# A change to a kernel

A Trainium2 kernel in raw Bass. Each change is traced through the code before it is run; then its result is given, and at the end why.

## The inputs

From the reference program:

~~~python
D_MODEL = 2048
BATCH = 1
SEQ = 256
DEPTH = 1
DEC_BATCH = 8
DEC_SEQ = 8
PAST_LEN = 256
PAGE_SIZE = 128
N_HEADS = 16
HEAD_DIM = D_MODEL // N_HEADS
KV_HEADS = 4
Q_PER_KV = N_HEADS // KV_HEADS
IDX_HEADS = 16
IDX_DIM = 64
TOPK_MAX = 256
Q_BLOCK = 64
N_BUCKETS = 32
MAX_DISTANCE = 128
HG_EXPAND = 128
HG_HEADS = D_MODEL // HG_EXPAND
HG_DK = HG_EXPAND
HG_DV = D_MODEL // HG_HEADS
HG_CHUNK = 32
MEM_LEN = 256
X_HEADS = 4
X_HEAD_DIM = D_MODEL // X_HEADS
D_FF = 11 * D_MODEL // 4
CONV_W = 3
EPS = 1e-6
A_WIDTH = N_HEADS * HEAD_DIM
KV_WIDTH = KV_HEADS * HEAD_DIM
B_WIDTH = HG_HEADS * HG_DV
HG_KWIDTH = HG_HEADS * HG_DK
MERGE_WIDTH = A_WIDTH
MIX_SIZES = (A_WIDTH, KV_WIDTH, KV_WIDTH, IDX_HEADS * IDX_DIM, IDX_HEADS, IDX_DIM,
             HG_KWIDTH, HG_KWIDTH, B_WIDTH, B_WIDTH, MERGE_WIDTH, MERGE_WIDTH)
MIX_WIDTH = sum(MIX_SIZES)
kernel_name = 'hybrid_dsa_hgrn2_memxattn_convffn_step'
~~~

The reference program's inputs, by name, type and shape:

~~~text
x_prompt: float32 [1, 256, 2048]
x_sample: float32 [8, 8, 2048]
mem_prompt: float32 [1, 256, 2048]
cache_k: float32 [1, 20, 128, 4, 128]
cache_v: float32 [1, 20, 128, 4, 128]
cache_idx_k: float32 [1, 20, 128, 64]
cache_mem_k: float32 [1, 8, 256, 4, 512]
cache_mem_v: float32 [1, 8, 256, 4, 512]
state_hgrn: float32 [1, 8, 16, 128, 128]
state_conv: float32 [1, 8, 2, 5632]
page_table: int32 [8, 2]
rel_bias: float32 [32, 16]
hg_lb: float32 [2, 2048]
g_pre_mix: float32 [1, 2048]
w_in: float32 [1, 2048, 16464]
hg_norm: float32 [1, 2048]
w_out: float32 [1, 2048, 2048]
g_post_mix: float32 [1, 2048]
g_pre_x: float32 [1, 2048]
g_mem: float32 [1, 2048]
w_xq: float32 [1, 2048, 2048]
w_xk: float32 [1, 2048, 2048]
w_xv: float32 [1, 2048, 2048]
w_xo: float32 [1, 2048, 2048]
g_post_x: float32 [1, 2048]
g_pre_ffn: float32 [1, 2048]
w_up: float32 [1, 2048, 11264]
conv_w: float32 [1, 3, 5632]
conv_b: float32 [1, 5632]
w_down: float32 [1, 5632, 2048]
g_post_ffn: float32 [1, 2048]
~~~

## The kernel

This version passes the check below. Parts that the changes do not touch are left out, as marked.

~~~python
import math
from contextlib import ExitStack
import numpy as np
import concourse.bass as bass
from concourse import mybir
FP32 = mybir.dt.float32
FP32R = mybir.dt.float32r
I32 = mybir.dt.int32
ALU = mybir.AluOpType
ACT = mybir.ActivationFunctionType
AX = mybir.AxisListType
P = 128
D = 2048
KD = D // P
SEQ = 256
DB, DT = 8, 8
NS = DB * DT
T = SEQ + NS
# ... lines 19 to 55 left out
CONST = {}
_at = 0
for _name, _cols in (("ident", 128), ("ones", 128), ("level", 6 * 32), ("blocks", 128), ("room", 960), ("causal", 512),
                     ("causal_new", 8), ("other_seq", 64), ("dist", NDIST), ("heads_of", 128),
                     ("w_place", 512), ("spread", 1024), ("scan_keep", T), ("seq_of", 8)):
    CONST[_name] = (_at, _cols)
    _at += _cols
NCONST = _at
def shape_constants():
    c = np.zeros((P, NCONST), np.float32)
    def put(name, a):
        o, n = CONST[name]
        a = np.asarray(a, np.float32).reshape(a.shape[0], n)
        c[:a.shape[0], o:o + n] = a
    put("ident", np.eye(P))
# ... lines 71 to 81 left out
    row = np.arange(NS)
# ... lines 83 to 92 left out
    seq, tok = np.arange(NS) // DT, np.arange(NS) % DT
    put("w_place", (np.arange(DB)[None, :, None] == seq[None, None]) & ((r % 8)[:, None, None] == tok[None, None]))
    put("spread", (seq[:, None, None] == np.arange(DB)[None, :, None]) & (tok[:, None, None] == (r % 8)[None, None]))
# ... lines 96 to 118 left out
def hybrid_layer(nc, A, O, const_dram):
    ctx = ExitStack()
    with ctx:
# ... lines 122 to 126 left out
        h_at = ring_at + 4 * R * KD * P
        hT = ctx.enter_context(nc.sbuf_tensor("h", [P, KD, T], FP32))[:]
        arena_at = h_at + 4 * KD * T
# ... lines 130 to 146 left out
        def alias(name, offset, *shape):
            return nc.alloc_sbuf_tensor_at(name, [P] + list(shape), FP32R, offset=offset)[:]
        h_lo = alias("h_low", h_at, KD, T)
        w_lo = alias("w_low", ring_at, R, KD, P)
        SPLIT_AT = ARENA - KD * T - 2 * KD * P
        x_hi = alias("x_high", arena_at + 4 * SPLIT_AT, KD, T)
        w_hi = alias("w_high", arena_at + 4 * (SPLIT_AT + KD * T), 2, KD, P)
        def bank(i, n=1):
            return psum[:, 512 * i:512 * (i + n)]
        consts = take(NCONST)
        def const(name, rows=P):
            o, n = CONST[name]
            return consts[0:rows, o:o + n]
        ident, ones = const("ident"), const("ones")
        level, blocks = const("level"), const("blocks")
        causal = const("causal").rearrange("p (a k) -> p a k", a=2)
# ... lines 163 to 179 left out
        zq_lo = alias("zq_low", arena_at + 4 * top[0], KD, T)
        zq = take(KD, T)
        MIX = top[0]
        x_raw = arena[:, MIX + 1024:MIX + 1024 + KD * T].rearrange("p (k t) -> p k t", t=T)
# ... lines 184 to 186 left out
        sel_s = take(T)
        key_out = take(3, 512)
        ik_out = take(3, IDX)
        m_lo = alias("m_low", arena_at + 4 * top[0], KD, MEM)
# ... lines 191 to 195 left out
        w_ik_lo = alias("w_index_low", arena_at + 4 * C0, KD, 80)
        w_ik_hi = alias("w_index_high", arena_at + 4 * top[0], KD, 80)
# ... lines 198 to 213 left out
        w_sel = take(DB, NS)
# ... lines 215 to 226 left out
        m_hi = alias("m_high", arena_at + 4 * M_HI, KD, MEM)
# ... lines 228 to 236 left out
        top[0] = CONST["causal"][0]
# ... lines 238 to 240 left out
        assert top[0] <= CONST["spread"][0]
        top[0] = BASE
        x_rows = take(3, D)
        m_rows = take(2, D)
        junk = hT.rearrange("p a b -> p (a b)")[:, 0:D]
        junk_m = zq.rearrange("p a b -> p (a b)")[:, 0:D]
        top[0] = MIX
# ... lines 248 to 250 left out
        vh = take(3, P)
# ... lines 252 to 255 left out
        a_T = take(3, P)
        eb = take(T)
        qb = take(T)
        ke = take(T)
        keN = take(3, P)
        s1 = take(P)
        s2 = take(P)
        v_m = take(DB, P)
        s_new = take(DB, P)
        gate = take(3, T)
        hgr = take(T)
        osq = take(T)
        o_n = take(T)
        o_r = take(T)
        oz = sqbuf[:, 0, 0:P]
        vf = o_n
        pcol = take(2, 3)
        assert top[0] <= SPLIT_AT
        top[0] = CONST["causal"][0]
        s_old = take(2, DB, P)
        f_e = take(T)
        qz = take(2 * (P + DT))
        qz_cols = qz.rearrange("p (h x) -> p h x", h=2)[:, :, 0:P].rearrange("p h (i c) -> p h i c", c=32)[:, :, :, 0:DT]
        assert top[0] <= CONST["scan_keep"][0]
        top[0] = BASE
        qx = take(KD, T)
        top[0] = MIX + KD * T
        kx = take(2, 2, D)
        assert top[0] <= SPLIT_AT
        kx_slot = [kx[:, 0], kx[:, 1],
                   hT.rearrange("p a b -> p (a b)")[:, 0:2 * D].rearrange("p (m d) -> p m d", m=2)]
        top[0] = CONST["level"][0]
        kxT = take(3, XH, MEM)
        px = take(2, MEM)
        smx2 = take(10, 4)
        assert top[0] <= NCONST
        top[0] = MIX
        qm = take(2, KD, 4 * 32)
        kx_slot.append(qm.rearrange("p a b c -> p (a b c)").rearrange("p (m d) -> p m d", m=2))
        oS = take(2, 512)
        assert top[0] <= MIX + KD * T
        kx_slot.append(arena[:, SPLIT_AT + KD * T:SPLIT_AT + KD * T + 2 * D].rearrange("p (m d) -> p m d", m=2))
        top[0] = SPLIT_AT
        pxm = take(2, 4, 2 * P)
        pp = take(2, XH, MEM)
        ppT = take(2, 2 * SEQ)
        assert top[0] <= SPLIT_AT + KD * T
        top[0] = BASE
        yT = take(FT, T)
        top[0] = BASE + 3 * D
        conv_rows = take(FF)
        assert top[0] <= BASE + FT * T
        top[0] = CONST["level"][0]
        conv_old = take(FT, 16)
        wd_hi = alias("w_down_high", arena_at + 4 * top[0], 2, DOWN_K, P)
        assert top[0] + 2 * DOWN_K * P <= NCONST
        top[0] = BASE + FT * T
        conv_new = take(FT, 18)
        part = DOWN_K * T
        y_hi = [alias("y_high0", arena_at + 4 * X_AT, DOWN_K, T)] + [alias(f"y_high{j}", arena_at + 4 * (top[0] + i * part), DOWN_K, T) for j, i in ((1, 1), (2, 0), (3, 2))]
        y_lo = [alias(f"y_low{j}", arena_at + 4 * (BASE + j * part), DOWN_K, T) for j in range(R)]
# ... lines 317 to 326 left out
        y_rows = take(3, D)
        S = {n: sem(n) for n in """
# ... lines 329 to 331 left out
            idx_zero iw_evac idx_mm idx_free page_T page_evac dup_ready iqs_ready sidx_mm sidx_relu sidx_sum selected
# ... lines 333 to 342 left out
        N = type("Semaphores", (), S)
# ... lines 344 to 351 left out
        V_ITEM = [(1, 64), (2, 64), (3, 48), (4, 32), (1, 80), (2, 80), (3, 64), (1, 96)]
        V_AT, P_AT = [1, 2, 3, 4, 9, 14, 19, 20], [5, 10, 15, 21]
        P_OUT = [n + 1 + (n >= 4) + (n >= 14) for n in range(KD)]
        def chunk_bank(c):
            return 2 + 2 * (c % 3) if c < XD * DB else 2
# ... lines 357 to 361 left out
        B_HG = 64
        B_OUT = B_HG + 6 * NHG
# ... lines 364 to 376 left out
        TOK = [(0, P), (P, P), (SEQ, NS)]
# ... lines 378 to 393 left out
        row_of_token = ident.rearrange("p (i h t) -> p h i t", h=4, t=DT)[:, 0:2]
# ... lines 395 to 399 left out
        def _(sp):
# ... lines 401 to 428 left out
            with sp.Fori(0, NHG // 2) as it:
                for e in range(2):
                    for g, col in enumerate((O_HF, O_HQ, O_HI, O_HG, O_GA, O_GB)):
                        n = 6 * e + g
                        slab(it * 12 + B_HG + n, n % R, w_in[:, :, ds(it * (2 * P) + col + e * P, P)])
# ... lines 434 to 443 left out
            def kx_load(i, src):
                slot, _ = kx_item(i)
                sp.dma_start(kx_slot[slot], src).then_inc(kx_loaded[slot], 16)
# ... lines 447 to 459 left out
            for b in (0, 2, 1, 3, 4, 5, 6, 7):
# ... lines 461 to 466 left out
                slot, _ = V_ITEM[b]
                sp.dma_start(kx_slot[slot], mem_v[b]).then_inc(kx_loaded[slot], 16)
# ... lines 469 to 488 left out
            for q in range(4):
# ... lines 490 to 495 left out
                sp.dma_start(O["y_sample"].rearrange("b t d -> (b t) d")[:, c], y_rows[0:NS, 2, c]).then_inc(N.final_sent, 16)
            sp.wait_ge(N.final_sent, 160)
        @block.tensor
        def _(pe):
            mm, tr = nc.tensor.matmul, nc.tensor.transpose
# ... lines 501 to 555 left out
            def chunk_waits(ready, at, per=1):
                return lambda q: pe.wait_ge(ready, at + per * (q + 1))
# ... lines 558 to 571 left out
            def rows_T(m):
                rows = TOK[m][1]
                pe.wait_ge(rows_loaded[m], 16)
                for q in range(4):
# ... lines 576 to 578 left out
                    for c in range(4):
                        f = 4 * q + c
                        last = tr(bank(2 + i % 6)[:, c * rows:(c + 1) * rows], x_rows[0:rows, m, f * P:(f + 1) * P],
                                  ident[0:rows, 0:rows])
# ... lines 583 to 588 left out
            for g, rows in enumerate(PAR_ROWS):
                last = tr(bank(0)[:, g * P:g * P + rows], par_rows[0:rows, g, :], ident[0:rows, 0:rows])
# ... lines 591 to 614 left out
            def memory_T(groups):
                pe.wait_ge(N.rows_act, KD + 2)
                for g in groups:
                    if g >= 4:
                        pe.wait_ge(N.m_evac, g - 3)
                    for c in range(2):
                        for m in range(2):
                            at, f = (2 * c + m) * P, 2 * g + c
                            last = tr(bank(3 + g % 4)[:, at:at + P], m_rows[:, m, f * P:(f + 1) * P], ident)
# ... lines 624 to 632 left out
            def index_weights():
                pe.wait_ge(N.ik_evac, 3)
                pe.wait_ge(N.setup_evac, 2)
                for m in range(2):
                    tr(bank(7)[:, m * H:(m + 1) * H], iwT[0:H, m * P:(m + 1) * P], ident[0:H, 0:H])
                mm(bank(7)[:, 64:64 + NS], const("heads_of", H), iwT[0:H, SEQ:T], start=True, stop=True)\
# ... lines 639 to 650 left out
            def values_T(j):
# ... lines 652 to 656 left out
                for m, (t0, rows) in enumerate(TOK):
                    last = tr(bank(7)[0:rows, m * P:(m + 1) * P], vT[:, j, t0:t0 + rows], ident)
                last.then_inc(N.v_T, 1)
            def index_pages():
                pe.wait_ge(N.idx_free, 16)
                pe.wait_ge(N.dup_ready, 1)
                for i in range(4):
                    for q in range(4):
                        last = tr(bank(2 + i)[:, q * P:(q + 1) * P], ik_dup[:, 4 * i + q].rearrange("p a d -> p (a d)"),
                                  ident)
# ... lines 667 to 675 left out
            def sample_sum(b):
                pe.wait_ge(N.sidx_relu, b + 1)
                mm(bank(2)[0:NS, 0:L_S], w_sel[:, b], relu_s[:, b % 2], start=b == 0, stop=b == DB - 1)\
                    .then_inc(N.sidx_sum, 1)
            def keys_out():
                for m, (t0, rows) in enumerate(TOK):
                    for h in range(KVH):
                        last = tr(bank(3 + m)[0:rows, h * P:(h + 1) * P], kT[:, h, t0:t0 + rows], ident)
                    last.then_inc(N.out_T, 1)
                for m, (t0, rows) in enumerate(TOK):
                    last = tr(bank(6)[0:rows, m * IDX:(m + 1) * IDX], ikd[0:IDX, t0:t0 + rows], ident[0:IDX, 0:IDX])
                last.then_inc(N.out_T, 1)
            for n in range(2, B_K):
                tile(n)
                if n == 6:
                    pe.wait_ge(N.rel_loaded, 16)
                    pe.wait_ge(N.const_loaded, 16)
                    mm(bank(7)[0:H, 0:NDIST], rel_sb[0:NB, :], const("dist", NB), start=True, stop=True)\
# ... lines 694 to 719 left out
            def memory_slab(n):
# ... lines 721 to 728 left out
                for k in range(R):
                    for m in (m_hi, m_lo):
                        for mt in range(2):
                            mm(bank(mt), m[:, R * j + k, mt * P:(mt + 1) * P], hi[:, k],
                               start=j == 0 and k == 0 and m is m_hi, stop=False)
                pe.wait_ge(N.slab_lo, B_MEM - B_SPLIT + n + 1)
                for k in range(R):
                    for mt in range(2):
                        last = mm(bank(mt), m_hi[:, R * j + k, mt * P:(mt + 1) * P], lo[:, k],
# ... lines 738 to 745 left out
            def prob_T(u):
                pe.wait_ge(N.s_prob, u + 1)
                if u >= 2:
                    pe.wait_ge(N.p_evac, u - 1)
                for i in range(3):
                    last = tr(bank(4 + u % 2)[:, i * P:(i + 1) * P], prob[:, u % 2, i * P:(i + 1) * P], ident)
                last.then_inc(N.p_T, 1)
            def weigh(u):
                pe.wait_ge(N.p_evac, u + 1)
                if u >= 2:
                    pe.wait_ge(N.o_evac, u - 1)
                o, c = bank(6 + u % 2), slice(u // QPK * P, (u // QPK + 1) * P)
                mm(o[:, 0:SEQ], vN[:, 0, c], probT[:, u % 2, 0:SEQ], start=True, stop=False)
                mm(o[:, P:SEQ], vN[:, 1, c], probT[:, u % 2, SEQ:384], start=False, stop=True).then_inc(N.pv_mm, 1)
            def page_T(b):
                pe.wait_ge(k_loaded[b % 2], 32 * (b // 2 + 1))
                pe.wait_ge(N.s_read, H)
                if b:
                    pe.wait_ge(N.kt_evac, 2 * b)
                for i in range(2):
                    for hh in range(2):
                        for pg in range(NPG):
                            h = 2 * i + hh
                            last = tr(bank(2 + i)[:, (2 * hh + pg) * P:(2 * hh + pg + 1) * P],
                                      k_page[:, b % 2, pg, h * P:(h + 1) * P], ident)
                    last.then_inc(N.kt_T, 1)
            def sample_attention(b):
                pe.wait_ge(N.b_staged, b + 1)
                pe.wait_ge(N.kt_evac, 2 * b + 2)
                pe.wait_ge(N.s_read, b + H)
                pe.wait_ge(N.p_evac, H)
                s = bank(4)
                mm(s[:, 0:T], const("spread", NS)[:, b * P:(b + 1) * P], sel_s[0:NS, :], start=True, stop=False,
                   skip_group_check=True)
                for h in range(KVH):
                    q4 = q_b[:, b % 2, 4 * h:4 * h + 4, :].rearrange("p g t -> p (g t)")
                    mm(s[32 * h:32 * h + 32, 0:PAST], q4, ktp[:, h, :], start=False, stop=False, skip_group_check=True)
                    last = mm(s[32 * h:32 * h + 32, PAST:T], q4, kT[:, h, SEQ:T], start=False, stop=True,
                              skip_group_check=True)
                last.then_inc(N.s_mm, 1)
            def sample_T(b):
                pe.wait_ge(N.s_prob, H + b + 1)
                pe.wait_ge(N.p_evac, H + b)
                for i in range(2):
                    tr(bank(5)[:, i * P:(i + 1) * P], prob[:, b % 2, i * P:(i + 1) * P], ident)
                tr(bank(5)[0:NS, 2 * P:3 * P], prob[:, b % 2, PAST:T], ident).then_inc(N.p_T, 1)
            def sample_weigh(b):
                pe.wait_ge(N.p_evac, H + b + 1)
                pe.wait_ge(N.o_evac, H)
                pe.wait_ge(N.o_rows, b)
                pe.wait_ge(v_loaded[b % 2], 32 * (b // 2 + 1))
                for pg in range(NPG):
                    for h in range(KVH):
                        mm(bank(6)[32 * h:32 * h + 32, 0:P], probT[:, b % 2, pg * P + 32 * h:pg * P + 32 * h + 32],
                           v_page[:, b % 2, pg, h * P:(h + 1) * P], start=pg == 0, stop=False, skip_group_check=True)
                for h in range(KVH):
                    last = mm(bank(6)[32 * h:32 * h + 32, 0:P], probT[0:NS, b % 2, 2 * P + 32 * h:2 * P + 32 * h + 32],
                              vN[0:NS, 2, h * P:(h + 1) * P], start=False, stop=True, skip_group_check=True)
                last.then_inc(N.pv_mm, 1)
            def sample_turn(b):
                pe.wait_ge(N.o_rows, b + 1)
                pe.wait_ge(N.o_evac, H + b)
                tr(bank(7)[:, 0:P], o_rows, ident).then_inc(N.pv_mm, 1)
# ... lines 809 to 840 left out
            def head(it, e, last_head=False):
                k1 = it * 2 + e + 1
                def tile(g):
                    n = 6 * e + g
                    pe.wait_ge(N.bank_free, it * 12 + B_HG + n + FREE - 1)
                    return n % R, it * 12 + B_HG - B_SPLIT + n + 1
# ... lines 847 to 874 left out
                pe.wait_ge(N.bank_free, it * 12 + B_HG + 6 * e + 3 + FREE)
                for m, (t0, rows) in enumerate(TOK):
                    last = tr(bank(7)[0:rows, m * P:(m + 1) * P], vf[:, t0:t0 + rows], ident)
# ... lines 878 to 880 left out
                for b in range(2):
                    for g, l, at, w in ((0, 6, 224, 64), (1, 6, 224, 64), (2, 5, 192, 32), (0, 5, 192, 32)):
                        s0 = b * P + 32 * g
                        t0 = b * P + 64 if l == 6 else s0 + 32
                        mm(bank(2 + b)[32 * g:32 * g + 32, at:at + w], lev[:, l, s0:s0 + 32], levq[:, l, t0:t0 + w],
                           start=True, stop=True, skip_group_check=True)
                    last = fine_levels(bank(2 + b), 6, range(4 * b, 4 * b + 4))
                last.then_inc(N.a_mm, 1)
                fine_levels(bank(6), 4, range(8, 10)).then_inc(N.a_mm, 1)
                pe.wait_ge(N.v_evac, KVH + k1)
                for m, (t0, rows) in enumerate(TOK):
                    last = tr(bank(7)[0:rows, m * P:(m + 1) * P], ke[:, t0:t0 + rows], ident)
                last.then_inc(N.ke_T, 1)
                project_one(5)
                def states():
                    pe.wait_ge(N.keN_ready, k1)
                    mm(bank(4)[:, 0:P], keN[:, 0], vh[:, 0], start=True, stop=True).then_inc(N.s1_mm, 1)
                    mm(bank(5)[:, 0:P], keN[:, 1], vh[:, 1], start=True, stop=True)
                    pe.wait_ge(N.vm_ready, k1)
                    for i in range(2):
                        r = slice(32 * i, 32 * i + 32)
                        last = mm(bank(2 + i)[:, 0:512], keN[r, 2], v_m[r, 4 * i:4 * i + 4, :], start=True, stop=True)
                    last.then_inc(N.st_mm, 1)
                    pe.wait_ge(sold_loaded[e], it * 16 + 16)
                    for hf in range(2):
                        for i in range(4):
                            last = mm(bank(7)[32 * i:32 * i + 32, 0:P], qz[:, P * hf + 32 * i:P * hf + 32 * i + 32],
                                      s_old[:, e, 4 * hf + i], start=hf == 0, stop=hf == 1, skip_group_check=True)
                    last.then_inc(N.st_mm, 1)
                def outputs():
                    o = bank(6)
                    mm(o[:, 0:P], vh[:, 0], a_T[:, 0], start=True, stop=True)
                    mm(o[:, P:SEQ], vh[:, 1], a_T[:, 1], start=True, stop=False)
                    pe.wait_ge(N.s1_ready, 2 * k1 - 1)
                    mm(o[:, P:SEQ], s1, qb[:, P:SEQ], start=False, stop=True)
                    mm(o[:, SEQ:T], vh[0:NS, 2], a_T[0:NS, 2, 0:NS], start=True, stop=False)
                    pe.wait_ge(N.s1_ready, 2 * k1)
                    mm(o[:, SEQ:T], oz, row_of_token, start=False, stop=True).then_inc(N.o_mm, 1)
                pe.wait_ge(N.aT_ready, k1)
                if last_head:
                    states()
                    outputs()
                else:
                    project_around(6, states, outputs)
                pe.wait_ge(N.osq_ready, k1)
                mm(bank(7)[:, 0:T], ones, osq, start=True, stop=True).then_inc(N.ss_mm, 1)
            pe.wait_ge(N.kt_evac, 2 * DB)
            by_chunks(B_HG, 1, h_lo, lambda q: pe.wait_ge(rows_loaded[q], 32), lambda q: None, b0=3)
            for it in range(NHG // 2 - 1):
                head(it, 0)
                head(it, 1)
            head(NHG // 2 - 1, 0)
            head(NHG // 2 - 1, 1, last_head=True)
            def norm_sums(i):
                pe.wait_ge(N.sq_added, (KD - 1) * (i + 1))
                for b in (2, 3):
                    mm(bank(b)[:, 0:T], ones, sqacc, start=True, stop=False)
                pe.wait_ge(N.n_sq, 5 * i + 1)
                for b in (2, 3):
                    mm(bank(b)[:, 0:T], ones, sqbuf[:, 1], start=False, stop=True).then_inc(N.n_mm, 1)
            def first_tiles(s0, i, in_hi, tiles):
                n0 = s0 - B_SPLIT
                def high(j, f):
                    mm(bank(j)[:, 0:T], w_hi[:, j, f, :], x_hi[:, f, :], start=f == 0, stop=False)
                def low_weights(j, f, stop=False):
# ... lines 946 to 979 left out
                three_products(3, n0 + 4, h_lo, N.h_low, KD * (i + 1), b=7).then_inc(N.slab_used, 1)
                for j in range(R):
                    pe.wait_ge(N.bank_free, s0 + FREE + (j + 1 if j < 2 else R + j - 1))
                    three_products(j, R + n0 + j + 1, h_lo, N.h_low, KD * (i + 1)).then_inc(N.slab_used, 1)
                last_pass = tiles // R - 1
                with pe.Fori(2, last_pass) as it:
                    for j in range(R):
                        pe.wait_ge(N.bank_free, it * R + s0 + j + FREE - 1)
                        three_products(j, it * R + n0 + j + 1, h_lo, N.h_low, KD * (i + 1)).then_inc(N.slab_used, 1)
                for j in range(R):
                    closes = i == 1 and j == R - 1
                    pe.wait_ge(N.bank_free, last_pass * R + s0 + j + FREE - 1)
                    three_products(j, last_pass * R + n0 + j + 1, h_lo, N.h_low, KD * (i + 1), chunks=closes,
                                   read=N.x_read if closes else None).then_inc(N.slab_used, 1)
            project_split(B_OUT, 16, zq_lo, N.in_lo, 8)
            norm_sums(0)
            first_tiles(B_XQ, 0, IN_XQ, 16)
            pe.wait_ge(N.bank_free, B_XQ + KD + FREE)
            def chunk_T(c):
                i, dt = c // XD, c % XD
                slot, loaded = kx_item(i)
                if dt == 0:
                    pe.wait_ge(kx_loaded[slot], loaded)
                if c >= 3:
                    pe.wait_ge(N.kx_edve, chunk_before(c))
                    pe.wait_ge(N.kx_eact, chunk_before(c))
                for x in range(XH):
                    for mt in range(2):
                        at = (x % 2) * MEM + mt * P
                        last = tr(bank(chunk_bank(c) + x // 2)[:, at:at + P],
                                  kx_slot[slot][:, mt, x * 512 + dt * P:x * 512 + (dt + 1) * P], ident)
                last.then_inc(N.kx_T, 1)
            def chunk_scores(c):
                b, dt = c // XD, c % XD
                pe.wait_ge(N.kx_edve, c + 1)
                pe.wait_ge(N.kx_eact, c + 1)
                if b < DB:
                    g, e = b // 4, b % 4
                    for x in range(XH):
                        last = mm(bank(g)[32 * x:32 * x + 32, 0:MEM], qm[:, g, 4 * x + dt, 32 * e:32 * e + 32],
                                  kxT[:, c % 3, x], start=e == 0 and dt == 0, stop=e == 3 and dt == XD - 1,
                                  skip_group_check=True)
                else:
                    for qt in range(2):
                        for x in range(XH):
                            last = mm(bank(4 + 2 * qt + x // 2)[:, (x % 2) * MEM:(x % 2 + 1) * MEM],
                                      qx[:, 4 * x + dt, qt * P:(qt + 1) * P], kxT[:, c % 3, x],
                                      start=dt == 0 and x % 2 == 0, stop=dt == XD - 1, skip_group_check=True)
                last.then_inc(N.sx_mm, 1)
            chunk_T(0)
            chunk_T(1)
            pe.wait_ge(N.qm_ready, DB)
            for c in range(0, XD * DB - 2, 2):
                chunk_T(c + 2)
                chunk_T(c + 3)
                chunk_scores(c)
                chunk_scores(c + 1)
            for c in range(XD * DB - 2, K_CHUNKS):
                if c + 2 < K_CHUNKS:
                    chunk_T(c + 2)
                chunk_scores(c)
                if c == XD * DB + 1:
                    pe.wait_ge(N.sx_prob, 2)
                    for g in range(2):
                        for mt in range(2):
                            last = tr(bank(0)[:, (2 * g + mt) * P:(2 * g + mt + 1) * P], px[:, g, mt * P:(mt + 1) * P], ident)
                    last.then_inc(N.px_T, 1)
            def sample_values(b):
                g, e = b // 4, b % 4
                slot, loaded = V_ITEM[b]
                pe.wait_ge(kx_loaded[slot], loaded)
                for mt in range(2):
                    for x in range(XH):
                        last = mm(bank(1 - g)[32 * x:32 * x + 32, 0:512], pxm[:, g, e, mt * P + 32 * x:mt * P + 32 * x + 32],
                                  kx_slot[slot][:, mt, x * 512:(x + 1) * 512], start=e == 0 and mt == 0,
                                  stop=e == 3 and mt == 1, skip_group_check=True)
                last.then_inc(N.vx_mm, 1)
            def prompt_T(x):
                if x >= 2:
                    pe.wait_ge(N.px_evac, x - 1)
                for mt in range(2):
                    for qt in range(2):
                        last = tr(bank(2 + x % 2)[:, mt * 256 + qt * P:mt * 256 + (qt + 1) * P],
                                  pp[:, qt, x, mt * P:(mt + 1) * P], ident)
                last.then_inc(N.px_T, 1)
            def prompt_values(x, parts=range(XD)):
                pe.wait_ge(N.px_evac, x + 1)
                for dt in parts:
# ... lines 1068 to 1070 left out
                    for mt in range(2):
                        last = mm(bank(4 + n % 2)[:, 0:SEQ], kx_slot[0][:, mt, n * P:(n + 1) * P],
                                  ppT[:, x % 2, mt * 256:(mt + 1) * 256], start=mt == 0, stop=mt == 1)
                    last.then_inc(N.vx_mm, 1)
            def values_T(g):
                pe.wait_ge(N.ox_evac, g + 1)
                for dt in range(XD):
                    last = tr(bank(2 + g)[:, dt * P:(dt + 1) * P], oS[:, g, dt * P:(dt + 1) * P], ident)
# ... lines 1079 to 1104 left out
            for f in range(FT):
                last = tr(bank(4 + f // 32)[:, (f % 32) * 16:(f % 32) * 16 + 16], conv_rows[0:16, f * P:(f + 1) * P],
                          ident[0:16, 0:16])
# ... lines 1108 to 1128 left out
            for f in range(FT):
# ... lines 1130 to 1132 left out
                last = tr(bank(4 + g % 2)[0:18, c * P:(c + 1) * P], conv_new[:, f, :], ident)
                if c == 3:
                    last.then_inc(N.cn_T, 1)
            for i in range(12):
# ... lines 1137 to 1141 left out
                for c in range(4):
                    last = tr(bank(OUT_BANKS[i % 4])[0:rows, c * P:(c + 1) * P], xT[:, 4 * q + c, t0:t0 + rows], ident)
                last.then_inc(N.xo_T, 1)
        @block.vector
        def _(dve):
# ... lines 1147 to 1171 left out
            for q in range(4):
                dve.wait_ge(N.x_T, 9 + q)
                V.tensor_copy(xT[:, 4 * q:4 * q + 4, SEQ:T], bank(2 + (8 + q) % 6)[:, 0:4 * NS].rearrange("p (c t) -> p c t", c=4))\
# ... lines 1175 to 1180 left out
            V.tensor_scalar(small[:, 8:11], small[:, 0:3], 1.0 / D, EPS, ALU.mult, ALU.add).then_inc(N.small_in, 1)
# ... lines 1182 to 1185 left out
            for m in range(3):
                last = V.tensor_scalar(diag[:, m], ident, small[:, 24 + m:25 + m], None, ALU.mult)
# ... lines 1188 to 1228 left out
            V.tensor_scalar(small[:, 11:13], small[:, 3:5], 1.0 / D, EPS, ALU.mult, ALU.add).then_inc(N.small_in, 1)
# ... lines 1230 to 1249 left out
            dve.wait_ge(N.idx_zero, 1)
# ... lines 1251 to 1258 left out
            V.tensor_tensor(w_sel, bank(7)[:, 64:64 + NS].rearrange("p (o c) -> p o c", o=1).broadcast_to([P, DB, NS]),
                            const("w_place").rearrange("p (b c) -> p b c", b=DB), ALU.mult).then_inc(N.iw_evac, 1)
# ... lines 1261 to 1294 left out
            def sample_begin():
                dve.wait_ge(N.sidx_sum, DB)
                st.did(V.memset(work[0:NS, 0:PAD_S], 3e38))
                st.did(V.tensor_copy(work[0:NS, PAD_S:PAD_S + PAST], bank(2)[0:NS, 0:PAST]))
                st.then(V.scalar_tensor_tensor(work[0:NS, PAD_S + PAST:PAD_S + L_S], const("causal_new", NS), 1e8,
                                               bank(2)[0:NS, PAST:L_S], ALU.mult, ALU.add))
                top(work[0:NS, 0:PAD_S + L_S], S_ROUNDS // 2, NS)
            def sample_end():
                top(work[0:NS, 0:PAD_S + L_S], S_ROUNDS - S_ROUNDS // 2, NS)
                w = work[0:NS, PAD_S:PAD_S + L_S]
                st.then(V.tensor_scalar(w, w, -2e38, NEG, ALU.is_gt, ALU.mult))
                st.did(V.tensor_copy(sel_s[0:NS, 0:PAST], w[:, 0:PAST]))
                new = w[:, PAST:L_S]
                st.then(V.tensor_tensor(new, new, const("causal_new", NS), ALU.add))
                V.tensor_tensor(sel_s[0:NS, PAST:T].rearrange("p (b t) -> p b t", t=DT),
                                new.rearrange("p (o t) -> p o t", o=1).broadcast_to([NS, DB, DT]),
                                const("other_seq", NS).rearrange("p (b t) -> p b t", t=DT), ALU.add).then_inc(N.selected, 1)
# ... lines 1312 to 1336 left out
            def memory_out(n):
                G = n // R
                dve.wait_ge(N.slab_used, B_MEM + n + 1)
                dve.wait_ge(N.out_sent, 96)
                if G:
                    dve.wait_ge(N.memo_sent, 16 * G)
# ... lines 1343 to 1392 left out
            slab_low(B_HG, 0)
# ... lines 1394 to 1404 left out
            slab_low(B_HG + 1, 1)
# ... lines 1406 to 1414 left out
            def head(it, e, last_head=False):
                k1 = it * 2 + e + 1
                s0 = it * 12 + B_HG + 6 * e + FREE
                def low(g):
                    n = 6 * e + g + 2
                    slab_low(it * 12 + B_HG + n, n % R)
                low(1)
                dve.wait_ge(N.logf_ready, k1)
                st.then(V.tensor_tensor_scan(f_b, const("scan_keep"), eb, 0.0, ALU.mult, ALU.add))
# ... lines 1424 to 1463 left out
                st.then(pairs(P, 2, 6, both[:, :, 0:192], a_T[:, 0:2]))
                V.tensor_copy(a_T[0:64, 0:2, 64:128], both[0:64, :, 224:288])
                for g in (0, 64):
                    V.tensor_copy(a_T[g:g + 32, 0:2, g + 32:g + 64], both[g:g + 32, :, 192:224])
                dve.wait_ge(N.a_mm, it * 4 + 2 * e + 2)
                pairs(NS, 1, 4, bank(6)[0:NS, 0:4 * 32].rearrange("p (o x) -> p o x", o=1), a_T[0:NS, 2:3, 0:NS])\
# ... lines 1470 to 1475 left out
                def states():
# ... lines 1477 to 1481 left out
                    for b in range(DB):
                        at = SEQ + (b + 1) * DT
                        last = V.scalar_tensor_tensor(s_new[:, b], s_old[:, e, b], eb[:, at - 1:at],
# ... lines 1485 to 1492 left out
                    dve.wait_ge(N.gate_ready, k1)
                    st.did(V.tensor_tensor(gate[:, 0], gate[:, 0], zq[:, NHG - 1], ALU.mult))
                    st.then(V.tensor_tensor(hgr, hgr, gate[:, 1], ALU.mult))
                    low(5)
                else:
                    states()
                    low(5)
                    variance()
                    forget(it, e + 1)
                dve.wait_ge(N.r_seed, k1)
                dve.wait_ge(N.v_ready, k1)
                st.then(refine_half(o_r, osq, ntmp))
                st.then(V.tensor_tensor(o_n, bank(6)[:, 0:T], o_r, ALU.mult))
                st.then(V.scalar_tensor_tensor(o_n, o_n, pcol[:, e, 2:3], hgr, ALU.mult, ALU.mult))
                if not last_head:
                    dve.wait_ge(N.gate_ready, k1)
                    st.then(V.tensor_tensor(o_n, o_n, gate[:, 1], ALU.mult))
                    st.then(V.tensor_tensor(gate[:, 0], gate[:, 0], zq[:, ds(it * 2 + e, 1)].rearrange("p o t -> p (o t)"),
                                            ALU.mult))
                V.tensor_tensor(zq[:, ds(it * 2 + e, 1)].rearrange("p o t -> p (o t)"), gate[:, 0], o_n, ALU.add)\
                    .then_inc(N.head_done, 1)
                if last_head:
                    for q in range(2, 4):
                        out_low(q)
                    states()
                else:
                    low(6)
            dve.wait_ge(N.memo_sent, 128)
            dve.wait_ge(N.idx_zero, 2)
            slab_low(B_HG + 2, 2)
            forget(0, 0)
            with dve.Fori(0, NHG // 2 - 1) as it:
                st.enter(it, 2 * HEAD_STEPS)
                head(it, 0)
                head(it, 1)
            st.leave(NHG // 2 - 1)
            head(NHG // 2 - 1, 0)
            head(NHG // 2 - 1, 1, last_head=True)
            dve.wait_ge(N.head_done, NHG)
            def squares_split(s0, i):
                st.then(V.memset(sqacc, 0.0))
                for f in range(KD - 1):
                    if f < 2:
                        slab_low(s0 + f + 2, f + 2)
                    dve.wait_ge(N.bank_free, s0 + FREE + f + 1)
                    V.tensor_tensor(sqacc, sqacc, sqbuf[:, f % 2], ALU.add).then_inc(N.sq_added, 1)
                    dve.wait_ge(N.sq_added, i * (KD - 1) + f + 1)
                    if 2 <= f:
                        slab_low(s0 + f + 2, (f + 2) % R)
            def slab_low_part(n, j, half):
                c = slice(8 * half, 8 * half + 8)
                if half == 0:
                    dve.wait_ge(N.slab_hi, n - B_SPLIT + 1)
                V.tensor_tensor(w_lo[:, j, c], ring[:, j, c], w_hi[:, j % 2, c].bitcast(FP32), ALU.subtract)\
                    .then_inc(N.slab_lo if half else N.half_low, 1)
            def chunk(a, q):
                return a[:, 4 * q:4 * q + 4]
            def inverse_root(nv, n_mm):
                dve.wait_ge(N.n_mm, n_mm)
                V.tensor_scalar(var, bank(3)[:, 0:T], -0.5 / D, -0.5 * EPS, ALU.mult, ALU.add).then_inc(N.n_var, 1)
# ... lines 1553 to 1588 left out
            def chunk_evac(c):
# ... lines 1590 to 1592 left out
                V.tensor_copy(kxT[:, c % 3, 0:2].rearrange("p a b -> p (a b)"), bank(chunk_bank(c))).then_inc(N.kx_edve, 1)
# ... lines 1594 to 1737 left out
            V.tensor_copy(y_rows[:, 1, 3 * 512:D], bank(OUT_BANKS[10 % 4])).then_inc(N.xo_edve, 1)
        @block.scalar
        def _(act):
# ... lines 1741 to 1814 left out
            for n in range(B_K, B_MEM):
# ... lines 1816 to 1824 left out
                if B_V + 1 <= n <= B_V + KVH:
# ... lines 1826 to 1828 left out
                    F(vN[0:NS, 2, j * P:(j + 1) * P], bank(7)[0:NS, 2 * P:3 * P], ACT.Copy).then_inc(N.v_evac, 1)
# ... lines 1830 to 1843 left out
                if n == B_QQ + 10:
# ... lines 1845 to 1849 left out
                    F(ik_out[0:NS, 2], bank(6)[0:NS, 2 * IDX:3 * IDX], ACT.Copy).then_inc(N.out_evac, 1)
# ... lines 1851 to 1861 left out
            def memory_evac(n):
                act.wait_ge(N.slab_used, B_MEM + n + 1)
                if n % R == R - 1:
                    G = n // R
                    if G == 0:
                        act.wait_ge(N.out_sent, 96)
                    else:
                        act.wait_ge(N.memo_sent, 16 * G)
                    for c in (slice(0, MEM), slice(MEM, 2 * MEM)):
                        F(mem_out[:, 0, c], bank(0)[:, c], ACT.Copy).then_inc(N.bank_free, 1)
            def send(n):
                if n % R == R - 1:
                    G = n // R
                    act.wait_ge(N.bank_free, B_MEM + n + 1 + FREE)
                    act.dma_start((new_mk if G < 4 else new_mv)[:, :, (G % 4) * 512:(G % 4 + 1) * 512], mem_out)\
# ... lines 1877 to 1901 left out
            def sample_prob_out(b):
# ... lines 1903 to 1908 left out
                F(probT[0:NS, b % 2, PAST:384], bank(5)[0:NS, PAST:384], ACT.Copy).then_inc(N.p_evac, 1)
# ... lines 1910 to 1960 left out
            act.wait_ge(N.slab_used, B_HG - 1)
            slab_high(0, 16 * (B_HG // R + 1))
# ... lines 1963 to 1967 left out
            slab_high(1, 16 * (B_HG // R + 1))
# ... lines 1969 to 1996 left out
            def forget(it, e, b=None):
                s0 = it * 12 + B_HG + 6 * e
# ... lines 1999 to 2003 left out
            def head(it, e, last_head=False):
                k1 = it * 2 + e + 1
                s0 = it * 12 + B_HG + 6 * e
                def high(g):
                    n = B_HG + 6 * e + g + 2
# ... lines 2009 to 2030 left out
                st.did(F(vh[:, 0:2], bank(7)[:, 0:2 * P].rearrange("p (m c) -> p m c", m=2), ACT.Copy))
                F(vh[0:NS, 2], bank(7)[0:NS, 2 * P:3 * P], ACT.Copy).then_inc(N.v_evac, 1)
# ... lines 2033 to 2038 left out
                F(keN[0:NS, 2], bank(7)[0:NS, 2 * P:3 * P], ACT.Copy).then_inc(N.keN_ready, 1)
# ... lines 2040 to 2080 left out
            def seed_of_sums(n_mm):
                act.wait_ge(N.n_mm, n_mm)
                st.then(F(rstd, bank(2)[:, 0:T], ACT.Ln, scale=1.0 / D, bias=small[:, 63:64]))
# ... lines 2084 to 2117 left out
            for c in range(K_CHUNKS):
# ... lines 2119 to 2121 left out
                F(kxT[:, c % 3, 2:4].rearrange("p a b -> p (a b)"), bank(chunk_bank(c) + 1), ACT.Copy).then_inc(N.kx_eact, 1)
# ... lines 2123 to 2226 left out
                met()
                F(hT[:, ds(it * 2 + e, 1)].rearrange("p o t -> p (o t)"), bank(e)[:, 0:T], ACT.Copy).then_inc(N.bank_free, 1)
            down_tile(0, 0, False, first=True)
            down_tile(0, 1, False)
            with act.Fori(1, KD // 2 - 1) as it:
                down_tile(it, 0, False)
                down_tile(it, 1, False)
            down_tile(KD // 2 - 1, 0, False)
            down_tile(KD // 2 - 1, 1, True)
            scaled(KD - 1)
            seed_of_sums(7)
            for g in range(FT // 4):
                act.wait_ge(N.cn_T, g + 1)
                F(x_out[0:18, g * 512:(g + 1) * 512], bank(4 + g % 2)[0:18], ACT.Copy).then_inc(N.cn_evac, 1)
            for i in range(12):
                q, m = i // 3, i % 3
                rows = TOK[m][1]
                if i != 10:
                    act.wait_ge(N.xo_T, i + 1)
                    F(y_rows[0:rows, m, q * 512:(q + 1) * 512], bank(OUT_BANKS[i % 4])[0:rows], ACT.Copy).then_inc(N.xo_eact, 1)
        @block.gpsimd
        def _(pool):
            G = nc.gpsimd
            pool.dma_start(pages[0:1, :], A["page_table"].rearrange("(o b) g -> o (b g)", o=1)).then_inc(N.pages_loaded, 16)
            pool.dma_start(rel_sb[0:NB, :], A["rel_bias"]).then_inc(N.rel_loaded, 16)
            pool.wait_ge(N.pages_loaded, 16)
            pool.wait_ge(N.xT_saved, 16)
            G.memset(iq_s, 0.0).then_inc(N.idx_zero, 1)
            pool.wait_ge(N.m_T, 8)
            for i in range(DB * NPG):
                pg = pool.value_load(pages[0:1, i:i + 1], min_val=0, max_val=POOL - 1)
                pool.dma_start(ik_page[:, i, :], A["cache_idx_k"][0][ds(pg, 1)].rearrange("o s d -> (o s) d"))\
                    .then_inc(N.ikpage_loaded, 16)
            pool.wait_ge(N.setup_evac, 2)
            pool.dma_start(bias_dram, dist_sb[0:H, :].rearrange("h (o n) -> h o n", o=1).broadcast_to([H, COPIES, NDIST])).then_inc(N.bias_stored, 16)
            pool.wait_ge(N.ikpage_loaded, 16 * DB * NPG)
            pool.wait_ge(N.x_read, 1)
            G.tensor_copy(ik_dup, ik_page.rearrange("p n (o d) -> p n o d", o=1).broadcast_to([P, DB * NPG, 2, IDX]))\
                .then_inc(N.dup_ready, 1)
            pool.wait_ge(N.out_evac, 5)
            pool.wait_ge(N.v_evac, KVH)
            for dst, src in ((new_k, key_out[:, 0:2]), (new_ks, key_out[0:NS, 2]), (new_v, vN[:, 0:2]),
                             (new_vs, vN[0:NS, 2]), (new_ik, ik_out[:, 0:2]), (new_iks, ik_out[0:NS, 2])):
                pool.dma_start(dst, src).then_inc(N.out_sent, 16)
            pool.wait_ge(N.selected, 3)
            pool.wait_ge(N.bias_stored, 16)
            def table(offset, ap):
                return bass.AP(tensor=bias_dram.tensor, offset=offset, ap=ap)
            at = DIST0 - (SEQ - 1) + P - 1
            for p in range(0, P, COPIES):
                rows = slice(p, p + COPIES)
                pool.dma_start(toep_rows[rows], table(at - p, [[NDIST - 1, COPIES], [COPIES * NDIST, H - 1], [1, SEQ]]))\
                    .then_inc(N.bias_loaded, 16)
                pool.dma_start(toep[H - 1][rows], table((H - 1) * COPIES * NDIST + at - p, [[NDIST - 1, COPIES], [1, SEQ]]))\
                    .then_inc(N.bias_loaded, 16)
            for h in range(H):
                rows = slice(h * DT, (h + 1) * DT)
                pool.dma_start(bias_s[rows, 0:PAST], table(h * COPIES * NDIST + DT - 1, [[NDIST - 1, DT], [1, PAST]]))\
# ... lines 2285 to 2297 left out
            def bias_and_mask(u):
                if u >= 2:
                    pool.wait_ge(N.s_read, u - 1)
                G.tensor_tensor(bm[:, u % 2, 0:P], toep[u][:, P:SEQ], sel_p[:, 0, 0:P], ALU.add).then_inc(N.bm_ready, 1)
                G.tensor_tensor(bm[:, u % 2, P:384], toep[u], sel_p[:, 1, :], ALU.add).then_inc(N.bm_ready, 1)
# ... lines 2303 to 2309 left out
                bias_and_mask(u)
            for b in range(2, DB):
                pool.wait_ge(N.kt_T, 2 * b - 2)
                k_loads(b)
                pool.wait_ge(N.pv_mm, ROWS_AT[b - 2])
                v_loads(b)
            def head_parameters(it, e):
                G.tensor_copy(pcol[:, e % 2], head_par[:, ds(it * 2 + e, 1), :].rearrange("p o c -> p (o c)"))\
                    .then_inc(N.pcol_ready, 1)
            def head(it, e, last_head=False):
                k1 = it * 2 + e + 1
                pool.wait_ge(N.head_done, it * 2 + e)
                if not last_head:
                    head_parameters(it, e + 1)
                pool.wait_ge(N.v_evac, KVH + k1)
                G.tensor_tensor(v_m[0:NS], vh[0:NS, 2].rearrange("p (o v) -> p o v", o=1).broadcast_to([NS, DB, P]),
                                const("seq_of", NS).rearrange("p (b o) -> p b o", o=1).broadcast_to([NS, DB, P]),
                                ALU.mult).then_inc(N.vm_ready, 1)
                if last_head:
                    pool.wait_ge(N.slab_used, B_OUT)
                    for q in range(3):
                        pool.wait_ge(N.head_done, 4 * (q + 1))
                        G.tensor_copy(x_hi[:, 4 * q:4 * q + 4], zq[:, 4 * q:4 * q + 4]).then_inc(N.in_hi, 1)
                pool.wait_ge(N.st_ready, k1)
                pool.dma_start(hg_out_p[ds(it * 2 + e, 1)].rearrange("o c v -> (o c) v"), s2).then_inc(N.state_sent, 16)
                pool.dma_start(hg_out_s[ds(it * 2 + e, 1)].rearrange("o c b v -> (o c) b v"), s_new)\
                    .then_inc(N.state_sent, 16)
            pool.wait_ge(N.o_evac, H + DB)
            G.memset(qz, 0.0).then_inc(N.idx_zero, 1)
            head_parameters(0, 0)
            pool.wait_ge(N.slab_used, B_HG + 3)
            pool.dma_start(xT, xt_dram).then_inc(N.xT_back, 16)
            with pool.Fori(0, NHG // 2 - 1) as it:
                head(it, 0)
                head(it, 1)
            head(NHG // 2 - 1, 0)
            head(NHG // 2 - 1, 1, last_head=True)
            pool.wait_ge(N.xT_back, 16)
            pool.wait_ge(N.head_done, NHG)
            pool.wait_ge(N.state_sent, 32 * NHG)
            G.memset(qm, 0.0).then_inc(N.qm_zero, 1)
            pool.wait_ge(N.slab_used, B_XQ + KD)
            G.memset(pxm, 0.0).then_inc(N.qm_zero, 1)
            pool.wait_ge(N.h_low, 2 * KD)
            pool.wait_ge(N.n_sq, 10)
            pool.dma_start(xt_dram, xT).then_inc(N.x_parked, 16)
            pool.wait_ge(N.conv_evac, 1)
            with pool.Fori(0, FT // 2) as it:
                for e in range(2):
                    f = ds(it * 2 + e, 1)
                    pool.wait_ge(N.y_done, two_back(it, 2, e))
                    G.tensor_copy(pcf[:, e], conv_par[:, f, :].rearrange("p o c -> p (o c)")).then_inc(N.ctx_ready, 1)
                    G.tensor_copy(a_ext[:, e, SEQ + 2:].rearrange("p (b t) -> p b t", t=DT + 2)[:, :, 0:2],
                                  conv_old[:, f, :].rearrange("p o (b t) -> p (o b) t", t=2)).then_inc(N.ctx_ready, 1)
            pool.wait_ge(N.out_sent, 96)
            pool.wait_ge(N.state_sent, 32 * NHG)
            pool.wait_ge(N.memo_sent, 128)
OUT_SHAPES = {
    "y_prompt": (1, SEQ, D), "y_sample": (DB, DT, D),
# ... lines 2369 to 2387 left out
~~~

## The check

Each version is built for the chip and then run in the instruction-level simulator with its race detector on. The run must end, and the outputs must be finite and agree with the reference within bounds. A version can fail by a data race, a semaphore race, a deadlock, NaN or inf, wrong values, a read of memory that it has not written, or a refusal by the build. The simulator fills memory that was never written with NaN and refuses most reads of bytes that still belong to an earlier tile.

## Change 1, to the kernel above

~~~diff
--- before.py
+++ after.py
@@ -284,6 +284,9 @@
         assert top[0] <= SPLIT_AT
         kx_slot = [kx[:, 0], kx[:, 1],
                    hT.rearrange("p a b -> p (a b)")[:, 0:2 * D].rearrange("p (m d) -> p m d", m=2)]
+        ident_r = alias("ident_rounded", arena_at + 4 * CONST["ident"][0], P)
+        kx_turn = [alias("kx_turn0", arena_at + 4 * (MIX + KD * T), 2, D), alias("kx_turn1", arena_at + 4 * (MIX + KD * T + 2 * D), 2, D),
+                   alias("kx_turn2", h_at, 2, D)]
         top[0] = CONST["level"][0]
         kxT = take(3, XH, MEM)
         px = take(2, MEM)
@@ -1006,8 +1009,8 @@
                 for x in range(XH):
                     for mt in range(2):
                         at = (x % 2) * MEM + mt * P
-                        last = tr(bank(chunk_bank(c) + x // 2)[:, at:at + P],
-                                  kx_slot[slot][:, mt, x * 512 + dt * P:x * 512 + (dt + 1) * P], ident)
+                        last = tr(bank(chunk_bank(c) + x // 2)[:, at:at + P].bitcast(FP32R),
+                                  kx_turn[slot][:, mt, x * 512 + dt * P:x * 512 + (dt + 1) * P], ident_r)
                 last.then_inc(N.kx_T, 1)
             def chunk_scores(c):
                 b, dt = c // XD, c % XD
~~~

### Trace

1. The diff, hunk by hunk.
- Setup: adds `ident_r` (FP32R, [P, P]) at `arena_at + 4 * CONST["ident"][0]`. Adds `kx_turn`, three FP32R names [P, 2, D] at arena words `MIX + KD * T` and `MIX + KD * T + 2 * D`, and at `h_at`.
- `chunk_T`: the transpose output becomes `bank(...)[...].bitcast(FP32R)`, the data becomes `kx_turn[slot]`, the identity becomes `ident_r`. Banks 2 to 7; semaphores `kx_loaded`, `kx_edve`, `kx_eact` and `kx_T` are unchanged.

2. Do the new addresses name the old bytes? `top[0] = MIX + KD * T` precedes `kx = take(2, 2, D)`, so `kx[:, 0]` starts at that word. `kx[:, 1]` starts 2 * 2048 = 4096 words later, which is the offset of `kx_turn1`. Slot 2 was `hT` flattened, words 0 to 4095, and `kx_turn2` starts at `h_at`. hT holds 16 * 320 = 5120 words, so the 4096 fit. Row order [2, D] matches `(m d)`.

3. Is the identity at arena word 0? `CONST["ident"]` is (0, 128). Later lines such as `top[0] = CONST["level"][0]` use constant offsets as arena offsets and check against `NCONST`, so `consts` begins the arena. Reuse begins at "level", after ident and ones, so the identity survives.

4. `kx_slot` later grows to five entries while `kx_turn` has three. Can `chunk_T` index 3 or 4? `kx_item` is left out. V_ITEM's first loads wait for 64 on slots 1 and 2, which fits three earlier K loads of 16 each. `chunk_scores` has `b < DB` plus one prompt item, so nine K items, three per slot over three slots. Slot 3 also overlaps `qm`, which is being read during the K phase. The printed lines therefore fit slots 0, 1, 2 only; an index of 3 would be a Python error.

5. Ordering of loads against reads. `sp.dma_start(kx_slot[slot], src).then_inc(kx_loaded[slot], 16)` writes the bytes. At `dt == 0`, `pe.wait_ge(kx_loaded[slot], loaded)` precedes the first transpose. Chunks c = 0, 4 and 32 wait; c = 1, 2, 3 follow on the same queue. The writer uses the FP32 name and the reader the FP32R alias, but the bytes are the same, so a check by address sees written, ordered memory.

6. Refilling a slot: `kx_T` is still incremented by the last transpose of the chunk, and matmuls complete in program order. The loader's wait is left out, but its signal has the same count and place.

7. PSUM reuse. c = 0, 1, 2 use banks 2/3, 4/5, 6/7; c = 3 returns to 2/3 after the `kx_edve` and `kx_eact` waits. c = 32 to 35 use 2/3, with the same waits. Each transpose writes 128 columns of 4 bytes; four fill a bank, 2048 bytes. Bank placement and size do not change.

8. Operand legality. Data and identity are both FP32R, and the output carries the same type. The Trainium skill's PSUM page says that transposes write the input dtype uncast, which agrees with the bitcast output. The 4-byte element keeps it clear of the two-slot rule for narrow transposes. The readers still read `bank(chunk_bank(c))` as FP32.

9. Is the data rounded as FP32R wants? Other printed FP32R operands, such as `x_hi`, are written by an engine under their FP32R name. Here nobody writes `kx_turn` or `ident_r` under those names: the DMA stores plain fp32 through `kx_slot`. A builder check that seeks a rounding producer could refuse this. An alias has no producer of the wrong type under its own name, however, and no printed rule says such a name is refused. The Trainium skill does not say. This stays open.

10. Values. A transpose only moves data, and identity entries are exactly 0 and 1. If the mode rounded instead, keys would lose low mantissa bits before a softmax, with no top-k selection behind these scores. The error would be small, finite and probably inside the bounds.

11. Weighing. Addresses, slots, waits and banks all close. The riskiest new access is the FP32R read of DMA-loaded fp32 in `kx_turn[slot]`, ordered by `pe.wait_ge(kx_loaded[slot], loaded)`. The remaining risk is a build refusal over unrounded FP32R input, then rounded values. The forecast is a pass, held with moderate confidence.

Verdict before the run: it passes the check (chance of passing: 60 in 100).

### Result

The version read memory that it had not written, or went out of bounds.

~~~text
RuntimeError: Attempt to read data for sbuf tensor ident_rounded_58 (id: 19) accessed memory that's potentially conflicting with
  - arena (line 130, 
~~~

## Trying a fix

The message is cut after `arena (line 130, `, but its first name suffices. A read under `ident_rounded` met bytes that still belong to `arena`. `CONST["ident"]` is (0, 128), and the existing transposes read those words as `ident`, an arena view. The added `ident_r = alias(...)` makes a second tensor there, and no printed line writes through it. Matching addresses do not transfer ownership, contrary to step 5. The `kx_turn` bytes too are written under other names: `kx_load` writes through `kx_slot`, so slots 0 and 1 belong to `arena`, slot 2 to `h`. One repair keeps FP32R operands under the names that wrote the bytes. A bitcast of the existing views does this without moving data. Writing `ident_r` in place would instead take the identity from later transposes that read `ident`.

~~~diff
--- before.py
+++ after.py
@@ -285,7 +285,6 @@
         kx_slot = [kx[:, 0], kx[:, 1],
                    hT.rearrange("p a b -> p (a b)")[:, 0:2 * D].rearrange("p (m d) -> p m d", m=2)]
-        ident_r = alias("ident_rounded", arena_at + 4 * CONST["ident"][0], P)
-        kx_turn = [alias("kx_turn0", arena_at + 4 * (MIX + KD * T), 2, D), alias("kx_turn1", arena_at + 4 * (MIX + KD * T + 2 * D), 2, D),
-                   alias("kx_turn2", h_at, 2, D)]
+        ident_r = ident.bitcast(FP32R)
+        kx_turn = [a.bitcast(FP32R) for a in kx_slot]
         top[0] = CONST["level"][0]
         kxT = take(3, XH, MEM)
~~~

The transposes keep FP32R data, identity and output, while each operand now belongs to the tensor that its writer used, so the ownership conflict goes. Addresses, waits and space totals stay the same. The new risk is the build: `arena` and `h` have plain FP32 writers, and a check for rounded FP32R producers could refuse views of them although it let the writerless aliases through. Rounded keys are a smaller risk. A pass is slightly more likely than not. Chance of passing: 57 in 100.

The patched version was refused by the build.

~~~text
DOES NOT COMPILE: [INTERNAL_ERROR] [NCC_INLA001] Unhandled exception with message: === BIR verification failed ===
Reason: Instruction output is consumed by FP32r matmult I-11910 but is not rounded to FP32r
Instruction: I-70
Opcode: DMACopy
Instruction Source: (DMACopy: I-70)Source Kernel "kernel:"File "kernel.py",line 404
Output index: 0
Argument AP:
Access Pattern: [[39872,128],[1,2048]]
Offset: 12216
Memory Location: {arena}@SB<0,69760>(128x159488)#Internal DebugInfo: <arena||[128, 39872]>
[cut]
~~~

### A second try, on top of the first

The first cause is not contradicted, but its patch fell short: it traded the ownership conflict for a refusal by the build. The message, cut at its end, says that FP32r matmult I-11910 consumes output of DMACopy I-70, at line 404 into `arena`, which is not rounded. The bitcasts made `arena`, with its plain FP32 writers, the operand's memory. So this try gives the operands FP32R tensors of their own and an engine that writes them rounded, as `G.tensor_copy` does for `x_hi`. Pool can round each loaded slot in place under `kx_turn`. `ident` must stay, because later transposes read it; its copy needs 128 other words. From "level" at 256, `kxT`, `px` and `smx2` take 3072 + 512 + 40 words, ending at 3880; `NCONST` is 4112 + `NDIST`. PE must wait for Pool instead of the load.

~~~diff
--- before.py
+++ after.py
@@ -285,10 +285,12 @@
         kx_slot = [kx[:, 0], kx[:, 1],
                    hT.rearrange("p a b -> p (a b)")[:, 0:2 * D].rearrange("p (m d) -> p m d", m=2)]
-        ident_r = ident.bitcast(FP32R)
-        kx_turn = [a.bitcast(FP32R) for a in kx_slot]
+        kx_turn = [alias("kx_turn0", arena_at + 4 * (MIX + KD * T), 2, D), alias("kx_turn1", arena_at + 4 * (MIX + KD * T + 2 * D), 2, D),
+                   alias("kx_turn2", h_at, 2, D)]
         top[0] = CONST["level"][0]
         kxT = take(3, XH, MEM)
         px = take(2, MEM)
         smx2 = take(10, 4)
+        ident_r = alias("ident_rounded", arena_at + 4 * top[0], P)
+        take(P)
         assert top[0] <= NCONST
         top[0] = MIX
@@ -1002,5 +1004,5 @@
                 slot, loaded = kx_item(i)
                 if dt == 0:
-                    pe.wait_ge(kx_loaded[slot], loaded)
+                    pe.wait_ge(N.idx_zero, i + 4)
                 if c >= 3:
                     pe.wait_ge(N.kx_edve, chunk_before(c))
@@ -2353,4 +2355,9 @@
             pool.wait_ge(N.slab_used, B_XQ + KD)
             G.memset(pxm, 0.0).then_inc(N.qm_zero, 1)
+            G.tensor_copy(ident_r, ident).then_inc(N.idx_zero, 1)
+            for i in range(DB + 1):
+                slot, loaded = kx_item(i)
+                pool.wait_ge(kx_loaded[slot], loaded)
+                G.tensor_copy(kx_turn[slot], kx_slot[slot]).then_inc(N.idx_zero, 1)
             pool.wait_ge(N.h_low, 2 * KD)
             pool.wait_ge(N.n_sq, 10)
~~~

Each FP32R operand now has a rounding writer under its own name. `idx_zero` has two printed increments, both on Pool and both earlier, so the identity makes three and item `i` makes `i + 4`; no new semaphore is needed. A refill that waits for `kx_T` also follows Pool's copy, and the old `f_e` and `qz` words are free after the heads. Risks are the in-place copy under two names, left-out waits, and keys rounded beyond the bounds. A pass is about even. Chance of passing: 52 in 100.

The patched version passed the check.

The run confirms that the repair passes build and simulator; it was not run on a chip. It cures both faults and keeps FP32R data, identity and output. It gives up unrounded keys, though the outputs from the rounded ones still met the bounds, and the direct step from load to transpose, since nine Pool copies now stand between. That each refill waits for `kx_T` rests on a left-out line. No hunk is proven alone.

## Why change 1 failed

Two rules decide the case. The check stated above refuses most reads of bytes that still belong to an earlier tile. Before the change `chunk_T` kept it by reading `kx_slot[slot]` and `ident`, the names through which the bytes were written.

The first try exposed the second rule: the build refuses an FP32R matmult, a transpose included, that it counts as consuming the output of an instruction that does not round to FP32R. The copy that the message names, at a left-out line before `kx_load`, writes 2048 columns of `arena` from word 12216, past the identity. So the refusal fits a check that takes the writers of the whole tensor rather than only those of the bytes read. The plain FP32 operands of the original transposes never met it. The version with change 1 got past the build although nothing wrote its aliases, so its refusal came only in the simulator.

A view of the old tensor, as the original transposes read it, satisfies the first rule, but read as FP32R it breaks the second. The first try was refused before it reached the simulator, so its ownership was not run. An alias with no writer broke the first here, at `ident_r`. A rounding write through the alias satisfies both.

The ownership refusal is the checker's alone: the Trainium skill's SBUF page gives an operand as a start address with steps and counts, so a chip would read the intended bytes. What an FP32R transpose does to unrounded fp32 values is not run.

The trace in hindsight. Step 5 went wrong: "the bytes are the same, so a check by address sees written, ordered memory." The check stated above goes by owner as well.

Step 9 held the deciding fact, "nobody writes `kx_turn` or `ident_r` under those names", but tested it only against a rounding rule. Its clause "no printed rule says such a name is refused" is false, since the stated check is such a rule. The rounding rule it suspected is real, as the first try showed, but it did not stop the aliases. The printed pattern showed what was missing: `w_lo` is filled by `V.tensor_tensor(w_lo[...`, under its own alias and by an engine.

Step 10 allowed for rounded keys within the bounds. The patched version rounds them on Pool before the transpose and passed, which bears that out for these inputs.

Step 11 ranked a build refusal first and missed the ownership refusal. It named `kx_turn[slot]` as the riskiest access, while the run stopped at `ident_r`. Step 4 accounted for the 64 in `V_ITEM` but not for its `(3, 48)` and `(4, 32)`; this does not bear on the failure. The recounts in steps 2 and 7 hold.

To carry over. When a change adds an alias over existing SBUF bytes, find a write through that alias between the last write of those bytes under another name and each read, so again after every refill; for most reads, equal addresses and a correct semaphore wait do not make the bytes readable in this simulator. If the alias is an FP32R matmul or transpose operand, let that write round to FP32R; a bitcast of memory written as plain FP32, as `arena` is here, is no substitute.
